# A change to a kernel

A Trainium2 kernel in raw Bass. Each change is traced through the code before it is run; then its result is given, and at the end why.

## The inputs

From the reference program:

~~~python
D_MODEL = 1024
BATCH = 1
SEQ = 512
DEPTH = 2
ATTN_HEAD_DIM = 64
ATTN_HEADS = D_MODEL // 128
ATTN_KV_HEADS = ATTN_HEADS // 4
ROPE_DIM = ATTN_HEAD_DIM // 4
ROPE_THETA = 500000.0
WINDOW = 128
ATTN_BLOCK = 128
MLSTM_HEAD_DIM = 128
MLSTM_HEADS = D_MODEL // 256
MLSTM_CHUNK = 64
CONV_WIDTH = 4
N_EXPERTS = 16
N_GROUPS = 4
EXPERTS_PER_GROUP = N_EXPERTS // N_GROUPS
TOP_K = 2
D_FF_EXPERT = D_MODEL // 2
MOE_BLOCK = 256
EPS = 1e-6
ATTN_Q_W = ATTN_HEADS * ATTN_HEAD_DIM
ATTN_KV_W = ATTN_KV_HEADS * ATTN_HEAD_DIM
MLSTM_W = MLSTM_HEADS * MLSTM_HEAD_DIM
IN_WIDTHS = (ATTN_Q_W, ATTN_KV_W, ATTN_KV_W, 2 * MLSTM_W, MLSTM_W, MLSTM_HEADS, MLSTM_HEADS, MLSTM_W, D_MODEL, D_MODEL)
D_IN = ATTN_Q_W + 2 * ATTN_KV_W + 4 * MLSTM_W + 2 * MLSTM_HEADS + 2 * D_MODEL
kernel_name = "hybrid_swa_mlstm_grouped_moe_trunk"
~~~

The reference program's inputs, by name, type and shape:

~~~text
x: float32 [1, 512, 1024]
c: float32 [1, 1024]
positions: int32 [1, 512]
ada_w: float32 [2, 1024, 6144]
ada_b: float32 [2, 6144]
norm_mix_w: float32 [2, 1024]
norm_ffn_w: float32 [2, 1024]
w_in: float32 [2, 1024, 4872]
b_igate: float32 [2, 4]
b_fgate: float32 [2, 4]
q_norm_w: float32 [2, 64]
k_norm_w: float32 [2, 64]
sinks: float32 [2, 8]
conv_w: float32 [2, 4, 1024]
conv_b: float32 [2, 1024]
mlstm_norm_w: float32 [2, 512]
w_attn_up: float32 [2, 512, 1024]
w_mlstm_up: float32 [2, 512, 1024]
w_out: float32 [2, 1024, 1024]
router_w: float32 [1024, 16]
router_bias: float32 [16]
w_gate: float32 [2, 16, 1024, 512]
w_up: float32 [2, 16, 1024, 512]
w_down: float32 [2, 16, 512, 1024]
~~~

## The kernel

This version passes the check below. Parts that the changes do not touch are left out, as marked.

~~~python
from contextlib import ExitStack
import numpy as np
import concourse.bass as bass
from concourse import mybir
ALU = mybir.AluOpType
ACT = mybir.ActivationFunctionType
F32 = mybir.dt.float32
BF16 = mybir.dt.bfloat16
I32 = mybir.dt.int32
U32 = mybir.dt.uint32
AX = mybir.AxisListType
P = 128
NEG = -1.0e30
THETA = 500000.0
EPS = 1e-6
MB = 64
# ... lines 17 to 30 stand in the diff
    o += [("gates", 0)]
    for m in range(8):
        o += [("mqk", m)]
        if m == 0:
# ... lines 35 to 54 stand in the diff
    o += [("rl", 0), ("lg", 0), ("rank", 0)]
    return {name: n for n, name in enumerate(o)}
def trunk(nc, x, c, positions, ada_w, ada_b, norm_mix_w, norm_ffn_w, w_in, b_igate, b_fgate,
          q_norm_w, k_norm_w, sinks, conv_w, conv_b, mlstm_norm_w, w_attn_up, w_mlstm_up, w_out,
          router_w, router_bias, w_gate, w_up, w_down, out):
    _, S, D = x.shape
    DEPTH = ada_w.shape[0]
    NT = S // P
    KD = D // P
# ... lines 64 to 68 left out
    HM = b_igate.shape[1]
# ... lines 70 to 84 left out
    with ExitStack() as ctx:
        def sb(name, shape, dt=F32):
            return ctx.enter_context(nc.sbuf_tensor(name, shape, dt))
        ring = sb("weight_ring", [P, RING, 4096])
        xs = sb("x_tokens", [P, NT, D])
        regA = sb("regA", [P, NT * D])
        hT = sb("h_features", [P, KD, S])
# ... lines 92 to 95 left out
        merged = sb("merged_features", [P, KD, S])
        xn = regA[:, :].rearrange("p (i d) -> p i d", i=NT)
        qk_rows = regA[:, 0:NT * 768].rearrange("p (i n) -> p i n", i=NT)
        attn_o = regA[:, 0:4 * S].rearrange("p (c t) -> p c t", c=4)
        rstack = regA[:, NT * 896:NT * 896 + S]
        v_rows = regA[:, NT * 768:NT * 768 + NT * P].rearrange("p (i n) -> p i n", i=NT)
# ... lines 102 to 112 left out
        crow = regP[0:KD, 1024 + P:1024 + 2 * P]
        rt = regP[:, 0:1024]
        mqkT = ring[:, 4, :].rearrange("p (m t) -> p m t", m=KD)
        prob = ring[:, 5, 0:2048].rearrange("p (b h n) -> p b h n", b=2, h=4)
        argm = ring[:, 5, 0:2048].rearrange("p (h t) -> p h t", h=HM)
        mo_t = ring[:, 5, 2048:4096].rearrange("p (i n) -> p i n", i=NT)
# ... lines 119 to 126 left out
        xT = mflat[:, 1024:1024 + KD * MB].rearrange("p (k r) -> p k r", k=KD)
# ... lines 128 to 130 left out
        yb = mflat[:, 3072:3584]
        zeros = vaug[:, :, :, :].rearrange("p a b c -> p (a b c)")[:, 0:D]
        rows4 = mflat[0:HM, D:D + 6 * S].rearrange("p (r t) -> p r t", r=6)
        yg = [hT[:, :, :].rearrange("p a b -> p (a b)").rearrange("p (i d) -> p i d", i=NT), xn]
        vflat = vaug[:, :, :, :].rearrange("p a b c -> p (a b c)")
        as8 = lambda ap: ap.rearrange("p (k n) -> p k n", k=KD)
        gate_w = [as8(ring[:, 1, :]), as8(ring[:, 3, :]), hT[:, :, :]]
        up_w = [as8(ring[:, 0, :]), as8(ring[:, 4, :]), as8(regA[:, :])]
        down_w = [[ring[:, 2, D * k:D * k + D] for k in range(FC)],
# ... lines 140 to 146 stand in the diff
            return buf[:, 512 * (n % 2):512 * (n % 2) + 512]
        ident = sb("ident", [P, P])
        ones = sb("ones", [P, P])
        onesb = sb("ones_bf16", [P, P], BF16)
        triu = sb("strictly_before_bf16", [P, P], BF16)
        mask = sb("window_mask", [P, 256])
        maskT = sb("causal_mask_T", [P, P])
        fold = sb("fold16", [P, E])
        cz = sb("c_padded", [P, KD, 32])
        rwz = sb("router_padded", [P, KD, 32])
# ... lines 157 to 166 left out
        A1 = sb("scale1", [P, KD])
        A2 = sb("scale2", [P, KD])
        wmc = sb("mlstm_norm_half", [P, HM])
        g1bc = sb("g1_rows", [P, D])
# ... lines 171 to 174 left out
        wgz = sb("gate_columns_padded", [P, KD, 32])
# ... lines 176 to 189 left out
        ps = [ctx.enter_context(nc.psum_tensor(f"bank{b}", [P, 512], F32)) for b in range(8)]
        pj = ps[0:2]
        att_s = [ps[2], ps[3]]
        att_t = [ps[4], ps[5]]
        mix_sems, moe_sems = [], []
        def lsem(name):
            s = ctx.enter_context(nc.semaphore(name))
            mix_sems.append(s)
            return s
# ... lines 199 to 202 left out
        def gsem(name):
            return ctx.enter_context(nc.semaphore(name))
# ... lines 205 to 209 left out
        head_in = [gsem(f"head_in{n}") for n in range(HEAD_ADA)]
# ... lines 211 to 213 left out
            "head_sq", "head_ask", "head_pow", "head_xn", "head_step"))
        yg_in = [[gsem(f"yg_in{k}_{i}") for i in range(NT)] for k in range(2)]
        w_dn = [gsem(f"w_down{p}") for p in range(BUF)]
        HELD = [len(range(p, E, BUF)) for p in range(BUF)]
        item_in = {n: lsem(f"{n}_in") for n in ("q", "kv", "mqk0", "mqk1", "mv", "mo", "ga0", "ga1", "ya", "yb",
# ... lines 219 to 225 stand in the diff
        pj_ready = lsem("pj_ready")
        pj_free = [lsem("pj_free0"), lsem("pj_free1")]
        dve_step, pow_ask, pow_done = (lsem(n) for n in ("dve_step", "pow_ask", "pow_done"))
        xn_ready, qk_ready, qk_sq = lsem("xn_ready"), lsem("qk_ready"), lsem("qk_sq")
        s_ready, s_read, m_ready, e_ready, p_norm, pt_ready, pt_evac, o_ready, o_evac = (lsem(n) for n in (
            "s_ready", "s_read", "m_ready", "e_ready", "p_norm", "pt_ready", "pt_evac", "o_ready", "o_evac"))
        rows_ready = lsem("rows_ready")
        gates_f, stack_zero = lsem("gates_f"), lsem("stack_zero")
        ma_ready, ma_act, w_ready, mb_ready, ic_ready, c_upd, hm_ready = (lsem(n) for n in (
            "ma_ready", "ma_act", "w_ready", "mb_ready", "ic_ready", "c_upd", "hm_ready"))
        tb_sum, merged_ready, x_upd, ffn_sq = (lsem(n) for n in ("tb_sum", "merged_ready", "x_upd", "ffn_sq"))
        conv_in, conv_z, conv_t = lsem("conv_in"), lsem("conv_z"), lsem("conv_t")
        routed, tables, combined = lsem("routed"), lsem("tables"), esem("combined")
# ... lines 239 to 248 left out
        SLOT = {"q": 3, "kv": 4, "mqk0": 5, "mqk1": 0, "mv": 1, "mo": 2, "ga0": 3, "ga1": 0, "ya": 1, "yb": 2,
                "gb0": 3, "gb1": 0, "wo0": 4, "wo1": 5}
        COLS = {"q": (AQ, 512), "kv": (AK, 256), "mqk0": (MQK, 512), "mqk1": (MQK + 512, 512), "mv": (MV, 512), "mo": (MO, 512),
                "ga0": (GA, 512), "ga1": (GA + 512, 512), "gb0": (GB, 512), "gb1": (GB + 512, 512)}
        def slot(name, k, w):
            return ring[:, SLOT[name], 0:k * w].rearrange("p (k n) -> p k n", k=k)
        def item(l, name):
# ... lines 256 to 261 left out
            return slot(name, 4, D), cols8({"ya": w_attn_up, "yb": w_mlstm_up}[name], l, 0, D)
# ... lines 263 to 266 left out
        def through(eng, name, i):
            eng.wait_ge(pj_ready, GI[(name, i)] + 1)
        def arrived(eng, name):
            eng.wait_ge(item_in[name], 16)
        def ready(eng, name, i=0):
            g = GI[(name, i)]
            eng.wait_ge(pj_ready, g + 1)
            return pj[g % 2], pj_free[g % 2]
        def h1_bank(i, half):
            return ps[4 + 2 * (i % 2) + half]
        def wait_reg(eng, sem, value):
            eng.wait_ge(sem, value)
            eng.sem_inc(passed, 1)
        def wait_head(eng, sem, t, each, k):
            if isinstance(t, int):
# ... lines 282 to 287 stand in the diff
            eng.wait_ge(ada_summed, n + 1)
        def start_layer(eng, l):
            if isinstance(l, int):
                eng.wait_ge(mix_cleared, l + 1)
            else:
# ... lines 293 to 298 left out
        def _(sp):
            def params(l):
# ... lines 301 to 308 left out
                rows(g1bc[:, :], lay(ada_b, l)[:, 2 * D:3 * D].to_broadcast([P, D]))
# ... lines 310 to 330 left out
            sp.dma_start(xs[:, :, :], x.rearrange("a (i p) d -> p (a i) d", p=P)).then_inc(x_in, 16)
            for j in range(1, HEAD_ADA):
# ... lines 333 to 336 left out
            with sp.Fori(0, DEPTH) as l:
                nxt = nc.s_assert_within(l + 1, 1, DEPTH - 1, skip_runtime_bounds_check_because="used where l < DEPTH - 1 only")
                def load_ada(n):
                    ahead, c_ = STREAM[n]
                    src = cols8(ada_w, DEPTH - 1 if ahead else l, 512 * c_, 512)
                    sp.dma_start(ada_home[ADA_SLOT[n]], src).then_inc(ada_in[ADA_SLOT[n]], 16)
# ... lines 343 to 345 left out
                sp.dma_start(xsave.rearrange("(i p) d -> p i d", p=P), xs[:, :, :]).then_inc(x_kept, 16)
                sp.wait_ge(head_sum, HEAD_ADA)
                for name in ("mqk0", "mqk1", "mv", "mo"):
                    load(l, name)
                wait_reg(sp, x_kept, l * 16 + 16)
                load_ada(0)
# ... lines 352 to 361 left out
                through(sp, "mqk", 7)
                load(l, "ga1")
                through(sp, "mv", NT - 1)
                load(l, "ya")
                through(sp, "mo", NT - 1)
                load(l, "yb")
                summed(sp, 0)
                load_ada(1)
                through(sp, "ga", 3)
                load(l, "gb0")
                summed(sp, 1)
                load_ada(2)
                summed(sp, 2)
                load_ada(3)
                through(sp, "ga", 7)
                load(l, "gb1")
                def load_gate(p, e):
                    sp.dma_start(gate_w[p], of(w_gate, l, e)).then_inc(w_gu[p], 16)
                def load_up(p, e):
                    sp.dma_start(up_w[p], of(w_up, l, e)).then_inc(w_gu[p], 16)
                def load_expert(p, e):
                    wait_reg(sp, gu_ready, blocks_through(sp, e - BUF))
                    load_gate(p, e)
# ... lines 385 to 396 stand in the diff
                        load(l, "wo1")
# ... lines 398 to 407 stand in the diff
                load_gate(2, 2)
                sp.wait_ge(xt_ready, 1)
                load_up(2, 2)
                with sp.If(l < DEPTH - 1):
                    sp.wait_ge(x_upd, NT)
# ... lines 413 to 428 left out
                with sp.If(l == DEPTH - 1):
                    for i in range(NT):
                        sp.wait_ge(combined, i + 1)
                        sp.dma_start(out[0, P * i:P * i + P, :], xs[:, i, :]).then_inc(out_done, 16)
            sp.wait_ge(out_done, 16 * NT)
        @block.gpsimd
        def _(pool):
# ... lines 436 to 448 left out
            po.memset(ones[:, :], 1.0)
# ... lines 450 to 481 left out
            with pool.Fori(0, DEPTH) as l:
# ... lines 483 to 489 left out
                for j in range(KD):
                    pool.wait_ge(tb_sum, j + 1)
                    po.tensor_tensor(merged[:, j, :], merged[:, j, :], tb[:, j % 2, :], ALU.add).then_inc(merged_ready, 1)
                def load_down(p, e):
                    if p != 1:
                        po.dma_start(ring[:, (2, 1, 5)[p], :].rearrange("p (k n) -> p k n", k=FC), of(w_down, l, e)).then_inc(w_dn[p], 16)
# ... lines 496 to 498 left out
                through(pool, "yb", 7)
# ... lines 500 to 532 left out
        def _(act):
# ... lines 534 to 538 left out
            ac.activation(cz[:, :, 0], ps[2][:, 0:KD], ACT.Silu).then_inc(act_const, 1)
            def square(t, i):
                ac.activation(head_squares, xs[:, i, :], ACT.Square, accum_out=ss[:, i:i + 1]).then_inc(head_sq, 1)
            def normalise(t, i):
                wait_head(act, head_pow, t, NT, i + 1)
                ac.activation(xn[:, i, :], xs[:, i, :], ACT.Copy, scale=rs[:, i:i + 1]).then_inc(head_xn, 1)
# ... lines 545 to 550 left out
            def head_rows(t):
                for j in range(HEAD_ADA):
                    wait_head(act, head_sum, t, HEAD_ADA, j + 1)
                    if j >= 2:
                        wait_head(act, head_bc, t, HEAD_ADA, j - 1)
# ... lines 556 to 569 left out
            with act.Fori(0, DEPTH) as l:
                for i in range(NT):
                    bank, free = ready(act, "q", i)
# ... lines 573 to 579 left out
                    bank, free = ready(act, "kv", i)
# ... lines 581 to 583 left out
                bank, free = ready(act, "gates")
                act.wait_ge(head_bc, HEAD_ADA)
# ... lines 586 to 588 left out
                def gates_act():
                    bank, free = ready(act, "gsum")
# ... lines 591 to 595 left out
                def conv_act(m):
                    bank, free = ready(act, "mqk", m)
# ... lines 598 to 609 left out
                def qkT_evac(i):
                    bank, free = ready(act, "qT", i)
                    ac.activation(qkT[:, 0:4, P * i:P * i + P], bank[:, :].rearrange("p (c t) -> p c t", c=4), ACT.Copy).then_inc(free, 1)
                    bank, free = ready(act, "kT", i)
# ... lines 614 to 629 left out
                def att_o(u):
                    n = u // HKV
                    act.wait_ge(o_ready, u // 2 + 1)
                    for g in range(HKV):
                        o4 = ps[6][64 * g:64 * g + 64, :].rearrange("p (a b t) -> p b a t", a=2, b=2)
# ... lines 635 to 637 left out
                for s in range(16):
# ... lines 639 to 642 left out
                    elif s < 12:
# ... lines 644 to 646 left out
                        bank, free = ready(act, "mv", i)
                        ac.activation(vaug[:, i, :, 0:DM], bank[:, :].rearrange("p (h n) -> p h n", h=HM), ACT.Copy).then_inc(free, 1)
                    else:
                        i = s - 12
                        bank, free = ready(act, "mo", i)
# ... lines 652 to 667 left out
                bank, free = ready(act, "rT")
# ... lines 669 to 672 left out
                def m_act_a(u):
# ... lines 674 to 678 left out
                    ac.activation(ke[:, u % 2, :], ps[b][:, 0:P], ACT.Copy, scale=colR[:, c_, 2, h:h + 1])
                    ac.activation(ex[:, u % 2, :], argm[:, h, P * c_:P * c_ + P], ACT.Exp, bias=colR[:, c_, 0, h:h + 1]).then_inc(ma_act, 1)
                def m_act_b(u):
                    c_, h = u // HM, u % HM
                    act.wait_ge(mb_ready, u + 1)
                    if c_ > 0:
                        if u >= HM + 2:
                            act.wait_ge(c_upd, u - 1)
                        ac.activation(icb[:, u % 2, :], ps[4 + u % 2][:, 256:256 + DM + 1], ACT.Copy,
# ... lines 688 to 690 left out
                for j in range(8):
                    bank, free = ready(act, "ga", j)
# ... lines 693 to 698 left out
                for j in range(8):
                    bank, free = ready(act, "gb", j)
# ... lines 701 to 703 left out
                for i in range(NT):
# ... lines 705 to 707 left out
                    ac.activation(squares, xs[:, i, :], ACT.Square, accum_out=ss[:, 4 + i:5 + i]).then_inc(ffn_sq, 1)
                for k in range(1, KD, 2):
                    bank, free = ready(act, "h2T", k)
                    ac.activation(hT[:, k, :], bank[:, :], ACT.Identity, scale=A2[:, k:k + 1],
                                  bias=modc[:, 24 + k:25 + k]).then_inc(free, 1)
                bank, free = ready(act, "rl")
                act.wait_ge(ffn_sq, NT)
                ac.activation(small[:, 0:512], bank[:, :], ACT.Copy).then_inc(free, 1)
                bank, free = ready(act, "lg")
# ... lines 717 to 721 left out
                def xt_act():
                    for k in range(0, KD, 2):
                        last = ac.activation(xT[:, k, :], ps[2][:, MB * k:MB * k + MB], ACT.Identity,
# ... lines 725 to 728 left out
                def silu_():
                    ac.activation(hsil[64:P, :], ps[3][0:64, :], ACT.Silu).then_inc(sil_ready, 1)
                def h_evac():
                    ac.activation(hxT[:, :, :].rearrange("p k r -> p (k r)"), ps[4][:, 0:FC * MB], ACT.Copy).then_inc(ht_evac, 1)
                def store_rows(b):
                    wait_reg(act, y_taken, b + 2)
                    for h in range(2):
                        act.dma_start(xd[bass.ds(b * MB, MB), 512 * h:512 * h + 512], yb[64 * h:64 * h + 64, :]).then_inc(y_out, 16)
# ... lines 737 to 778 left out
        def _(pe):
            te = nc.tensor
            pe.wait_ge(const_in, 16 * 4)
            pe.wait_ge(pool_const, 2)
            te.transpose(ps[2][:, 0:KD], crow, ident[0:KD, 0:KD]).then_inc(c_cols, 1)
            pe.wait_ge(act_const, 3)
            pe.wait_ge(dve_const, 3)
            def column_sums(bank, rows):
                for q in range(4):
                    ins = te.matmul(bank[:, q:q + 1], rows[:, P * q:P * q + P], ones[:, 0:1], start=True, stop=True)
                return ins
            def param_columns(t):
                wait_head(pe, params_in, t, 14 * 16, 14 * 16)
                te.transpose(ps[2][:, 0:P], prm[:, :], ident[:, :]).then_inc(param_cols, 1)
            def head_mods():
                for j in range(HEAD_ADA + 1):
                    if j < HEAD_ADA:
# ... lines 796 to 799 left out
                        for k in range(KD):
                            g = k % 4
                            ins = te.matmul(pj[j % 2][32 * g:32 * g + 32, :], cz[:, k, :], w[:, k, :], start=(k < 4), stop=(k >= 4))
                        ins.then_inc(head_sum, 1)
                    if j >= 1:
# ... lines 805 to 807 left out
                        column_sums(ps[2 + (j - 1) % 2], mrow[:, (j - 1) % 2, :]).then_inc(head_bc, 1)
# ... lines 809 to 812 left out
            with pe.Fori(0, DEPTH) as l:
                start_layer(pe, l)
                def take(name, i=0):
                    g = GI[(name, i)]
                    if g >= 2:
                        pe.wait_ge(pj_free[g % 2], g // 2)
# ... lines 819 to 830 stand in the diff
                        pe.wait_ge(h1_low, i - 1)
                        pe.wait_ge(h1_high, i - 1)
                    for k in range(KD):
                        ins = te.transpose(h1_bank(i, k // 4)[:, P * (k % 4):P * (k % 4) + P], xn[:, i, P * k:P * k + P], ident[:, :])
                        if k % 4 == 3:
                            ins.then_inc(h1_ready, 1)
                def token_group(name, i, w):
                    arrived(pe, name)
                    bank = take(name, i)
                    wv = slot(name, 8, w)
                    for k in range(KD):
                        ins = te.matmul(bank[:, 0:w], hT[:, k, P * i:P * i + P], wv[:, k, :], start=(k == 0), stop=(k == KD - 1))
                    ins.then_inc(pj_ready, 1)
                def feature_group(name, m, rhs, kn, w):
                    part = name if w == D else f"{name}{m // (w // P)}"
                    arrived(pe, part)
                    bank = take(name, m)
                    wv = slot(part, kn, w)
                    c0 = P * (m % (w // P))
                    for k in range(kn):
                        ins = te.matmul(bank[:, :], wv[:, k, c0:c0 + P], rhs[:, k, :], start=(k == 0), stop=(k == kn - 1))
                    ins.then_inc(pj_ready, 1)
# ... lines 853 to 862 left out
                bank = take("gates")
                for k in range(KD):
                    g = k % 4
                    ins = te.matmul(bank[32 * g:32 * g + 32, :], wgz[:, k, :], hT[:, k, :], start=(k < 4), stop=(k >= 4))
                ins.then_inc(pj_ready, 1)
                def qk_transposes(i):
                    pe.wait_ge(qk_ready, i + 1)
                    for name, c0, n in (("qT", 0, 4), ("kT", 4, 2)):
                        bank = take(name, i)
                        for m in range(n):
                            ins = te.transpose(bank[:, P * m:P * m + P], qk_rows[:, i, P * (c0 + m):P * (c0 + m) + P], ident[:, :])
                        ins.then_inc(pj_ready, 1)
                def att_scores(u):
                    n, g = u // HKV, u % HKV
                    if u == 0:
                        pe.wait_ge(head_read, HEAD_ADA + 1)
# ... lines 879 to 883 left out
                    for h in range(4):
# ... lines 885 to 889 left out
                        if n:
                            ins = te.matmul(bank[:, o:o + 256], q, qkT[r:r + 64, 4 + g, P * (n - 1):P * (n + 1)], start=True, stop=True)
                        else:
                            ins = te.matmul(bank[:, o + P:o + 256], q, qkT[r:r + 64, 4 + g, 0:P], start=True, stop=True)
                    ins.then_inc(s_ready, 1)
                def att_ptrans(u):
# ... lines 896 to 899 left out
                    for kb in range(0 if n else 1, 2):
                        for h in range(4):
                            ins = te.transpose(att_t[kb][:, P * h:P * h + P], prob[:, u % 2, h, P * kb:P * kb + P], ident[:, :])
                    ins.then_inc(pt_ready, 1)
                def att_out(u):
# ... lines 905 to 908 left out
                    for kb in range(0 if n else 1, 2):
                        for g in range(HKV):
                            ins = te.matmul(ps[6][64 * g:64 * g + 64, :], v_rows[:, n - 1 + kb, 64 * g:64 * g + 64], pT[:, g, kb, :],
                                            start=(kb == 0 or n == 0), stop=(kb == 1))
                    ins.then_inc(o_ready, 1)
                for s in range(16):
                    if s < 8:
                        feature_group("mqk", s, hT, 8, 512)
                        if s == 0:
                            pe.wait_ge(gates_f, 1)
                            te.matmul(take("gsum")[0:36, :], fold36[:, :], gate_parts, start=True, stop=True).then_inc(pj_ready, 1)
                    elif s < 12:
                        token_group("mv", s - 8, 512)
                    else:
                        token_group("mo", s - 12, 512)
# ... lines 924 to 932 left out
                bank = take("rT")
                for i in range(NT):
                    ins = te.transpose(bank[:, P * i:P * i + P], rstack[:, P * i:P * i + P], ident[:, :])
                ins.then_inc(pj_ready, 1)
                for h in range(HM):
                    bank = take("mubc", h)
                    te.matmul(bank[:, :], ident[0:HM, h:h + 1].to_broadcast([HM, P]), rows4[:, 5, :], start=True, stop=True).then_inc(pj_ready, 1)
                bank = take("dec")
                for h in range(HM):
                    ins = te.matmul(bank[:, 4 * h:4 * h + 4], ident[0:HM, h:h + 1].to_broadcast([HM, P]), g16[:, 24:28], start=True, stop=True)
                ins.then_inc(pj_ready, 1)
                pe.wait_ge(pj_free[GI[("mo", NT - 1)] % 2], GI[("mo", NT - 1)] // 2 + 1)
# ... lines 945 to 947 left out
                def m_a(u):
# ... lines 949 to 954 left out
                    te.transpose(ps[b][:, 0:P], kf, ident[:, :])
                    te.matmul(ps[b][:, P:2 * P], kf, mqkT[:, h, P * c_:P * c_ + P], start=True, stop=True).then_inc(ma_ready, 1)
                def m_b(u):
                    c_, h = u // HM, u % HM
                    pe.wait_ge(w_ready, u + 1)
                    pe.wait_ge(ma_act, u + 1)
                    if u >= 2:
                        pe.wait_ge(c_upd, u - 1)
                    ins = te.matmul(ps[4 + u % 2][:, 0:DM + 1], wS[:, u % 2, :], vaug[:, c_, h, :], start=True, stop=True)
# ... lines 964 to 969 stand in the diff
                for j in range(8):
                    feature_group("ga", j, hT, 8, 512)
                    for u in (2 * j, 2 * j + 1):
                        m_a(u)
# ... lines 974 to 984 stand in the diff
                    bank = take("hmT", i)
                    for h in range(HM):
                        ins = te.transpose(bank[:, P * h:P * h + P], mo_t[:, i, P * h:P * h + P], ident[:, :])
                    ins.then_inc(pj_ready, 1)
                for j in range(8):
                    if j >= 2:
                        feature_group("gb", j, hT, 8, 512)
                    if j == 0:
# ... lines 993 to 1005 stand in the diff
                                            slot(f"wo{k // 4}", 4, D)[:, k % 4, 512 * h:512 * h + 512], start=(k == 0), stop=(k == KD - 1))
                        ins.then_inc(pj_ready, 1)
                pe.wait_ge(xn_ready, NT)
                for k in range(KD):
                    bank = take("h2T", k)
                    for i in range(NT):
                        ins = te.transpose(bank[:, P * i:P * i + P], xn[:, i, P * k:P * k + P], ident[:, :])
                    ins.then_inc(pj_ready, 1)
                g = GI[("h2T", KD - 1)]
                pe.wait_ge(pj_free[g % 2], g // 2 + 1)
                pe.wait_ge(pj_free[1 - g % 2], (g - 1) // 2 + 1)
                bank = take("rl")
                for k in range(KD):
                    g = k % 4
                    ins = te.matmul(bank[32 * g:32 * g + 32, :], rwz[:, k, :], hT[:, k, :], start=(k < 4), stop=(k >= 4))
                ins.then_inc(pj_ready, 1)
                g = GI[("rl", 0)]
                pe.wait_ge(pj_free[g % 2], g // 2 + 1)
                bank = take("lg")
                for i in range(NT):
                    ins = te.matmul(bank[:, E * i:E * i + E], small[:, P * i:P * i + P], fold[:, :], start=True, stop=True)
                ins.then_inc(pj_ready, 1)
                pe.wait_ge(routed, 1)
                bank = take("rank")
                for i in range(NT):
                    for j in range(i):
                        te.matmul(bank[:, E * i:E * i + E], onesb[:, :], Mb[:, j, :], start=(j == 0), stop=False)
                    te.matmul(bank[:, E * i:E * i + E], triu[:, :], Mb[:, i, :], start=(i == 0), stop=True)
                for j in range(NT):
                    ins = te.matmul(bank[:, E * NT:E * NT + E], onesb[:, :], Mb[:, j, :], start=(j == 0), stop=(j == NT - 1))
                ins.then_inc(pj_ready, 1)
                pe.wait_ge(tables, 1)
                nb = te.value_load(tabs[0:1, 47:48], min_val=E, max_val=MAXB)
                start_experts(pe, l)
                nb1 = te.value_load(tabs[0:1, 48:49], min_val=E - 1, max_val=MAXB - 1)
                def x_transposes(p):
                    for k in range(KD):
                        ins = te.transpose(ps[(2, 6)[k % 2]][:, MB * k:MB * k + MB], xg[p][:, P * k:P * k + P],
                                           ident[MB * p:MB * p + MB, MB * p:MB * p + MB])
                    ins.then_inc(xt_ready, 1)
                def gate_up(p):
                    for k in range(KD):
                        for part in range(2):
                            w = (gate_w, up_w)[part][p]
                            ins = te.matmul(ps[3][64 * part:64 * part + 64, :], xT[:, k, :], w[:, k, :], start=(k == 0), stop=(k == KD - 1))
                    ins.then_inc(gu_ready, 1)
                def h_transposes(b):
                    wait_reg(pe, hx_ready, b + 1)
                    for k in range(FC):
                        ins = te.transpose(ps[4][:, MB * k:MB * k + MB], hx[:, P * k:P * k + P], ident[0:MB, 0:MB])
                    ins.then_inc(ht_ready, 1)
                def down(p):
                    for k in range(FC):
                        for half in range(2):
                            ins = te.matmul(ps[5][64 * half:64 * half + 64, :], hxT[:, k, :], down_w[p][k][:, 512 * half:512 * half + 512],
# ... lines 1061 to 1082 left out
                with pe.Fori(0, nb1) as b:
                    e1 = te.value_load(tabs[0:1, bass.ds(b + 1, 1)], min_val=0, max_val=E - 1)
                    e0 = te.value_load(tabs[0:1, bass.ds(b, 1)], min_val=0, max_val=E - 1)
# ... lines 1086 to 1107 left out
        def _(dve):
# ... lines 1109 to 1154 left out
            def head_cols(t):
                wait_head(dve, param_cols, t, 1, 1)
                hlink(ve.tensor_copy(pc[:, :], ps[2][:, 0:P]))
# ... lines 1158 to 1163 left out
            for j in range(HEAD_ADA):
                dve.wait_ge(head_bc, j + 1)
                hlink(ve.tensor_copy(modc[:, 4 * j:4 * j + 4], ps[2 + j % 2][:, 0:4]))
# ... lines 1167 to 1169 left out
            def h1_evac(i):
                dve.wait_ge(h1_ready, 2 * i + 2)
                for k in range(4, KD):
# ... lines 1173 to 1178 left out
            with dve.Fori(0, DEPTH) as l:
                n = [0]
                asks = [0]
                def link(ins):
                    n[0] += 1
                    ins.then_inc(dve_step, 1)
                    dve.wait_ge(dve_step, n[0])
                def ask_power():
                    asks[0] += 1
                    ve.sem_inc(pow_ask, 1)
# ... lines 1189 to 1208 stand in the diff
                    ada_there(dve, n)
                    acc, w = sum_buf(n), ada_home[ADA_SLOT[n]]
                    for k in range(KD)[part]:
                        if k == 0:
                            link(ve.tensor_scalar(acc, w[:, 0, :], cz[:, 0, 0:1], None, ALU.mult))
                        else:
                            link(ve.scalar_tensor_tensor(acc, w[:, k, :], cz[:, k, 0:1], acc, ALU.mult, ALU.add))
                    if part.stop == KD:
                        ve.sem_inc(ada_summed, 1)
# ... lines 1218 to 1247 left out
                bank, free = ready(dve, "gsum")
# ... lines 1249 to 1298 left out
                def gate_rows():
# ... lines 1300 to 1303 left out
                    ch = [slice(P * i, P * i + P) for i in range(NT)]
                    for t in ch:
                        ins = ve.tensor_tensor_scan(b_[:, t], ones[0:HM, :], lf[:, t], 0.0, ALU.mult, ALU.add)
# ... lines 1307 to 1345 left out
                for h in range(HM):
                    bank, free = ready(dve, "mubc", h)
# ... lines 1348 to 1350 left out
                bank, free = ready(dve, "dec")
                link(ve.tensor_copy(decb[:, :, :].rearrange("p h c -> p (h c)"), bank[:, 0:16]))
                ve.sem_inc(free, 1)
                def m_w(u):
# ... lines 1355 to 1358 left out
                    ve.scalar_tensor_tensor(wS[:, u % 2, :], ps[2 + u % 2][:, P:2 * P], KSCALE, ex[:, u % 2, :], ALU.mult, ALU.mult).then_inc(w_ready, 1)
                def m_state(u):
                    c_, h = u // HM, u % HM
                    dve.wait_ge(mb_ready, u + 1)
                    if c_ == 0:
                        ins = ve.tensor_copy(num[:, h, :], ps[4 + u % 2][:, 0:DM + 1])
                    else:
                        dve.wait_ge(ic_ready, u - HM + 1)
                        ins = ve.tensor_tensor(num[:, h, :], ps[4 + u % 2][:, 0:DM + 1], icb[:, u % 2, :], ALU.add)
                    link(ins)
                    kv = ps[6 + u % 2][:, 0:DM + 1]
                    if c_ == 0:
                        link(ve.tensor_scalar(cst[:, h, :], kv, KSCALE, None, ALU.mult))
# ... lines 1372 to 1377 stand in the diff
                    link(ve.scalar_tensor_tensor(fin[:, 0:4], den, -1.0, den, ALU.mult, ALU.max))
                    link(ve.tensor_tensor(fin[:, 0:4], fin[:, 0:4], colR[:, c_, 3, :], ALU.max))
                    link(ve.reciprocal(fin[:, 0:4], fin[:, 0:4]))
                    hv = num[:, :, 0:DM]
                    link(ve.tensor_tensor(hv, hv, fin[:, 0:4].unsqueeze(2).to_broadcast([P, HM, DM]), ALU.mult))
# ... lines 1383 to 1387 left out
                    mo = mo_t[:, c_, :].rearrange("p (h n) -> p h n", h=HM)
                    link(ve.tensor_scalar(mo, mo, 1.0, None, ALU.add))
                    link(ve.tensor_tensor(mo, mo, hv, ALU.mult))
                    ve.tensor_tensor(mo, mo, fin[:, 8:12].unsqueeze(2).to_broadcast([P, HM, DM]), ALU.mult).then_inc(hm_ready, 1)
                ve.memset(fin[:, :], 0.0)
                for j in range(8):
                    for u in (2 * j, 2 * j + 1):
                        m_w(u)
                        if u >= 1:
                            m_state(u - 1)
                            if u % HM == 0:
                                m_finish(u // HM - 1)
                    bank, free = ready(dve, "ya", j)
# ... lines 1401 to 1412 stand in the diff
                    ve.tensor_tensor(hmT[:, :, P * i:P * i + P], bank[:, :].rearrange("p (h t) -> p h t", h=HM),
                                     wmc[:, :].unsqueeze(2).to_broadcast([P, HM, P]), ALU.mult).then_inc(free, 1)
                for j in range(8):
                    bank, free = ready(dve, "yb", j)
                    g = GI[("gb", j)]
                    dve.wait_ge(pj_free[g % 2], g // 2 + 1)
                    link(ve.scalar_tensor_tensor(tb[:, j % 2, :], tb[:, j % 2, :], 1.0, bank[:, :], ALU.add, ALU.mult))
                    ve.sem_inc(free, 1)
# ... lines 1421 to 1427 stand in the diff
                        bank, free = ready(dve, "wo", 2 * i + h)
                        link(ve.scalar_tensor_tensor(regP[:, 0:512], bank[:, :], 0.5, g1bc[:, 512 * h:512 * h + 512], ALU.mult, ALU.mult))
# ... lines 1430 to 1435 stand in the diff
                    ve.tensor_scalar(xn[:, i, :], xs[:, i, :], rs[:, 4 + i:5 + i], None, ALU.mult).then_inc(xn_ready, 1)
                for k in range(0, KD, 2):
                    bank, free = ready(dve, "h2T", k)
                    ve.tensor_scalar(hT[:, k, :], bank[:, :], A2[:, k:k + 1], modc[:, 24 + k:25 + k], ALU.mult, ALU.add).then_inc(free, 1)
                g = GI[("lg", 0)]
# ... lines 1441 to 1487 left out
                bank, free = ready(dve, "rank")
# ... lines 1489 to 1495 left out
                link(ve.tensor_tensor_scan(cum, ones[:, 0:E], nbk, 0.0, ALU.mult, ALU.add))
# ... lines 1497 to 1528 left out
                def xt_dve():
                    for k in range(1, KD, 2):
                        last = ve.tensor_scalar(xT[:, k, :], ps[6][:, MB * k:MB * k + MB], A2[:, k:k + 1], modc[:, 24 + k:25 + k], ALU.mult, ALU.add)
                    last.then_inc(xt_evac_d, 1)
                def y_row():
                    ve.tensor_tensor(yb, ps[5][:, :], g2bc[:, :], ALU.mult).then_inc(y_taken, 1)
# ... lines 1535 to 1539 left out
                ve.tensor_tensor(hx, ps[3][64:P, :], hsil[64:P, :], ALU.mult).then_inc(hx_ready, 1)
                dve.wait_ge(xt_ready, 2)
                xt_dve()
                with dve.Fori(0, nb1) as b:
                    dve.wait_ge(sil_ready, b + 2)
                    dve.wait_ge(ht_ready, b + 1)
                    ve.tensor_tensor(hx, ps[3][64:P, :], hsil[64:P, :], ALU.mult).then_inc(hx_ready, 1)
# ... lines 1547 to 1554 left out
                def combine(k, i):
                    dve.wait_ge(yg_in[k][i], l * 16 + 16)
                    hlink(ve.scalar_tensor_tensor(xs[:, i, :], yg[k][:, i, :], wsel[:, k, i:i + 1], xs[:, i, :], ALU.mult, ALU.add))
# ... lines 1558 to 1596 left out
~~~

## The check

Each version is built for the chip and then run in the instruction-level simulator with its race detector on. The run must end, and the outputs must be finite and agree with the reference within bounds. A version can fail by a data race, a semaphore race, a deadlock, NaN or inf, wrong values, a read of memory that it has not written, or a refusal by the build. The simulator fills memory that was never written with NaN and refuses most reads of bytes that still belong to an earlier tile.

## Change 1, to the kernel above

~~~diff
--- before.py
+++ after.py
@@ -17,14 +17,10 @@
 RING = 6
 BUF = 3
 HEAD_ADA = 4
-STREAM = [(0, c) for c in range(HEAD_ADA, 12)] + [(1, c) for c in range(HEAD_ADA)]
-N_HALVED = 4
-ADA_AT = {("ya", 2): 0, ("ya", 4): 1, ("ya", 6): 2, ("gb", 0): 3, ("yb", 0): 4, ("yb", 1): 5, ("yb", 2): 6, ("yb", 3): 7,
-          ("yb", 4): 8, ("yb", 5): 9, ("yb", 6): 10, ("yb", 7): 11}
-ADA_SLOT = ("x", "x", "x", "x", "A", "x", "A", "x", "A", "x", "A", "x")
+STREAM = [(0, 6), (0, 7), (0, 8), (0, 9), (0, 4), (0, 5), (0, 10), (0, 11)] + [(1, c) for c in range(HEAD_ADA)]
+N_HALVED = 3
+ADA_SLOT = ("x", "x", "x", "x", "A", "x", "A", "x", "A", "x", "A", 1)
 def group_order(NT, NH, HM):
-    def sums(name, i):
-        return [("ada", ADA_AT[name, i])] if (name, i) in ADA_AT else []
     o = []
     for i in range(NT):
         o += [("q", i), ("kv", i)]
@@ -35,20 +31,19 @@
             o += [("gsum", 0)]
         if 1 <= m <= NT:
             o += [("qT", m - 1), ("kT", m - 1)]
-        o += sums("mqk", m)
     for i in range(NT):
-        o += [("mv", i)] + sums("mv", i)
+        o += [("mv", i)]
     for i in range(NT):
-        o += [("mo", i)] + sums("mo", i)
+        o += [("mo", i)]
     o += [("rT", 0)] + [("mubc", h) for h in range(HM)] + [("dec", 0)]
     for j in range(8):
-        o += [("ga", j), ("ya", j)] + sums("ya", j)
-    o += [("gb", 0)] + sums("gb", 0) + [("gb", 1)]
+        o += [("ga", j), ("ya", j)]
+    o += [("gb", 0), ("gb", 1)]
     o += [("hmT", i) for i in range(NT)]
     for j in range(8):
         if j >= 2:
             o += [("gb", j)]
-        o += [("yb", j)] + sums("yb", j)
+        o += [("yb", j)]
     for i in range(NT):
         o += [("wo", 2 * i), ("wo", 2 * i + 1)]
     o += [("h2T", k) for k in range(8)]
@@ -140,7 +135,7 @@
                   [regB[:, D * k:D * k + D] for k in range(FC - 1)] + [vflat[:, 0:D]],
                   [ring[:, 5, D * k:D * k + D] for k in range(FC)]]
         head_w = [as8(ring[:, 0, :]), as8(ring[:, 1, :]), as8(ring[:, 2, :]), hT[:, :, :]]
-        ada_home = {"x": as8(xs[:, :, :].rearrange("p i d -> p (i d)")), "A": as8(regA[:, :])}
+        ada_home = {"x": as8(xs[:, :, :].rearrange("p i d -> p (i d)")), "A": as8(regA[:, :]), 1: as8(ring[:, 1, :])}
         mrow = regU[:, 0:1024].rearrange("p (b n) -> p b n", b=2)
         def sum_buf(n):
             buf = regU if n < N_HALVED else regP
@@ -219,7 +214,7 @@
                                                 "gb0", "gb1", "wo0", "wo1")}
         x_kept = gsem("x_kept_out")
         ada_in = {at: lsem(f"ada_in_{at}") for at in ada_home}
-        ada_summed = lsem("ada_summed")
+        ada_summed, ada_total, ada_read = lsem("ada_summed"), lsem("ada_total"), lsem("ada_read")
         xg_in, y_out = [esem("xg_in0"), esem("xg_in1")], esem("y_out")
         g2_in, x_back = gsem("g2_in"), gsem("x_back")
         h1_ready, h1_low, h1_high = (lsem(n) for n in ("h1_ready", "h1_low", "h1_high"))
@@ -282,6 +277,8 @@
                 eng.wait_ge(sem, t * each + k)
             else:
                 wait_reg(eng, sem, t * each + k)
+        def ada_bank(n):
+            return ps[6][:, 256:512] if n < N_HALVED else ps[2 + n % 2][:, :]
         def ada_there(eng, n):
             eng.wait_ge(ada_in[ADA_SLOT[n]], 16 * ADA_SLOT[:n + 1].count(ADA_SLOT[n]))
         def summed(eng, n):
@@ -385,12 +382,12 @@
                     load_up(p, e)
                 through(sp, "ya", 7)
                 load_ada(4)
+                load_ada(11)
                 summed(sp, 3)
                 load_ada(5)
-                load_gate(0, 0)
                 through(sp, "hmT", NT - 1)
                 load(l, "wo0")
-                for n in range(6, len(STREAM)):
+                for n in range(6, len(STREAM) - 1):
                     summed(sp, n - 2)
                     load_ada(n)
                     if n == 7:
@@ -398,10 +395,12 @@
                     if n == 9:
                         through(sp, "gb", 3)
                         load_gate(1, 1)
-                summed(sp, len(STREAM) - 1)
+                summed(sp, 9)
                 sp.dma_start(xs[:, :, :], xsave.rearrange("(i p) d -> p i d", p=P)).then_inc(x_back, 16)
                 through(sp, "gb", 7)
                 load_up(0, 0)
+                summed(sp, len(STREAM) - 1)
+                load_gate(0, 0)
                 through(sp, "wo", 2 * NT - 1)
                 load_up(1, 1)
                 sp.wait_ge(pj_ready, GI[("rl", 0)] + 1)
@@ -819,12 +818,13 @@
                     return pj[g % 2]
                 def mod_sum(n):
                     summed(pe, n)
-                    bank = take("ada", n)
+                    if n >= 2:
+                        pe.wait_ge(ada_read, n - 1)
                     if STREAM[n][1] in (4, 5, 10, 11):
-                        ins = te.matmul(bank[:, :], ones[:, :], sum_buf(n), start=True, stop=True)
+                        ins = te.matmul(ada_bank(n), ones[:, :], sum_buf(n), start=True, stop=True)
                     else:
-                        ins = column_sums(bank, sum_buf(n))
-                    ins.then_inc(pj_ready, 1)
+                        ins = column_sums(ada_bank(n), sum_buf(n))
+                    ins.then_inc(ada_total, 1)
                 def h1_transposes(i):
                     wait_reg(pe, head_xn, l * NT + i + 1)
                     if i >= 2:
@@ -964,6 +964,8 @@
                     if c_ > 0:
                         pe.wait_ge(c_upd, u - HM + 1)
                         ins = te.matmul(ps[4 + u % 2][:, 256:256 + DM + 1], mqkT[:, h, P * c_:P * c_ + P], cst[:, h, :], start=True, stop=True)
+                    if u % HM == 0 and 1 <= u // HM <= N_HALVED:
+                        mod_sum(u // HM - 1)
                     if c_ < NT - 1:
                         ins = te.matmul(ps[6 + u % 2][:, 0:DM + 1], ke[:, u % 2, :], vaug[:, c_, h, :], start=True, stop=True)
                     ins.then_inc(mb_ready, 1)
@@ -974,11 +976,8 @@
                         if u >= 1:
                             m_b(u - 1)
                     feature_group("ya", j, attn_o, 4, D)
-                    if ("ya", j) in ADA_AT:
-                        mod_sum(ADA_AT["ya", j])
                 m_b(15)
                 feature_group("gb", 0, hT, 8, 512)
-                mod_sum(ADA_AT["gb", 0])
                 feature_group("gb", 1, hT, 8, 512)
                 for i in range(NT):
                     pe.wait_ge(hm_ready, i + 1)
@@ -993,13 +992,15 @@
                         for g in (GI[("hmT", NT - 1)], GI[("hmT", NT - 2)]):
                             pe.wait_ge(pj_free[g % 2], g // 2 + 1)
                     feature_group("yb", j, hmT, 4, D)
-                    mod_sum(ADA_AT["yb", j])
+                    mod_sum(N_HALVED + j)
                 pe.wait_ge(merged_ready, 8)
                 for i in range(NT):
                     for h in range(2):
                         if h == 0 and i == 0:
                             arrived(pe, "wo0")
                             arrived(pe, "wo1")
+                        if i == 1 and h == 0:
+                            mod_sum(len(STREAM) - 1)
                         bank = take("wo", 2 * i + h)
                         for k in range(KD):
                             ins = te.matmul(bank[:, :], merged[:, k, P * i:P * i + P],
@@ -1189,20 +1190,21 @@
                     dve.wait_ge(pow_done, asks[0])
                 def mod_chunk(n):
                     ahead, j = STREAM[n]
-                    bank, free = ready(dve, "ada", n)
+                    dve.wait_ge(ada_total, n + 1)
+                    bank = ada_bank(n)
                     if ahead:
                         link(ve.tensor_copy(modn[:, 4 * j:4 * j + 4], bank[:, 0:4]))
                     elif j in (4, 5):
                         h = j - 4
-                        link(ve.tensor_tensor(g1bc[:, 512 * h:512 * h + 512], bank[:, :], g1bc[:, 512 * h:512 * h + 512], ALU.add))
+                        link(ve.tensor_tensor(g1bc[:, 512 * h:512 * h + 512], bank, g1bc[:, 512 * h:512 * h + 512], ALU.add))
                     elif j in (10, 11):
                         r = 64 * (j - 10)
                         wait_reg(dve, g2_in, l * 32 + 32)
                         link(ve.tensor_tensor(g2bc[r:r + 64, :], bank[r:r + 64, :], g2bc[r:r + 64, :], ALU.add))
                     else:
                         link(ve.tensor_copy(modc[:, 4 * j:4 * j + 4], bank[:, 0:4]))
-                    ve.sem_inc(free, 1)
-                    if j == 9:
+                    ve.sem_inc(ada_read, 1)
+                    if not ahead and j == 9:
                         link(ve.tensor_tensor(modc[:, 24:40], modc[:, 24:40], pc[:, 84:100], ALU.add))
                         link(ve.scalar_tensor_tensor(A2[:, :], modc[:, 32:40], 1.0, pc[:, 8:16], ALU.add, ALU.mult))
                 def sum_ada(n, part=slice(0, KD)):
@@ -1372,6 +1374,8 @@
                     elif c_ < NT - 1:
                         link(ve.tensor_scalar(cst[:, h, :], cst[:, h, :], decb[:, h, c_:c_ + 1], None, ALU.mult))
                         link(ve.scalar_tensor_tensor(cst[:, h, :], kv, KSCALE, cst[:, h, :], ALU.mult, ALU.add))
+                    if u % HM == 0 and 1 <= u // HM <= N_HALVED:
+                        mod_chunk(u // HM - 1)
                     ve.sem_inc(c_upd, 1)
                 def m_finish(c_):
                     den = num[:, :, DM]
@@ -1401,12 +1405,10 @@
                     g = GI[("ga", j)]
                     dve.wait_ge(pj_free[g % 2], g // 2 + 1)
                     ve.scalar_tensor_tensor(merged[:, j, :], merged[:, j, :], 1.0, bank[:, :], ALU.add, ALU.mult).then_inc(free, 1)
-                    sum_ada(j // 2, slice(0, 4) if j % 2 == 0 else slice(4, KD))
-                    if ("ya", j) in ADA_AT:
-                        mod_chunk(ADA_AT["ya", j])
+                    if j // 2 < N_HALVED:
+                        sum_ada(j // 2, slice(0, 4) if j % 2 == 0 else slice(4, KD))
                 m_state(15)
                 m_finish(NT - 1)
-                mod_chunk(ADA_AT["gb", 0])
                 sum_ada(N_HALVED)
                 for i in range(NT):
                     bank, free = ready(dve, "hmT", i)
@@ -1421,7 +1423,7 @@
                     ve.sem_inc(tb_sum, 1)
                     if N_HALVED + 1 + j < len(STREAM):
                         sum_ada(N_HALVED + 1 + j)
-                    mod_chunk(ADA_AT["yb", j])
+                    mod_chunk(N_HALVED + j)
                 wait_reg(dve, x_back, l * 16 + 16)
                 for i in range(NT):
                     for h in range(2):
@@ -1430,6 +1432,8 @@
                         ve.sem_inc(free, 1)
                         link(ve.tensor_tensor(xs[:, i, 512 * h:512 * h + 512], xs[:, i, 512 * h:512 * h + 512], regP[:, 0:512], ALU.add))
                     ve.sem_inc(x_upd, 1)
+                    if i == 0:
+                        mod_chunk(len(STREAM) - 1)
                     dve.wait_ge(ffn_sq, i + 1)
                     link(ve.tensor_scalar(ss[:, 4 + i:5 + i], ss[:, 4 + i:5 + i], 1.0 / D, EPS, ALU.mult, ALU.add))
                     ask_power()
~~~

### Trace

1. Hunks in order.
- `STREAM`, `N_HALVED = 3`, `ADA_SLOT` (last entry now `1`): columns reordered to 6,7,8,9,4,5,10,11, then ahead 0..3. `ADA_AT` goes.
- `group_order`: all `("ada", n)` groups leave the `pj` order, so every later `GI` shifts.
- `ada_home` gains key 1, ring slot 1.
- New semaphores `ada_total`, `ada_read`, plus `ada_in_1`, all `lsem`.
- `ada_bank(n)`: `ps[6][:, 256:512]` for n<3, else `ps[2 + n % 2]`.
- SP: `load_ada(11)` after `ya` 7; `load_gate(0, 0)` moves behind `summed(11)`; x restore waits for `summed(9)`.
- PE: `mod_sum` uses `ada_bank`; calls sit in `m_b(4)`, `m_b(8)`, `m_b(12)`, after each `yb`, and before `wo` 2.
- DVE: `mod_chunk` waits `ada_total` and increments `ada_read`; calls sit in `m_state(4/8/12)`, after each `yb`, and after `wo` i=0.

2. Are all twelve sums formed and consumed once, in order? DVE: j=0..5 of the ya loop give sums 0,1,2 by halves; `sum_ada(N_HALVED)` gives 3; the yb loop gives 4+j, so 4..11. Chunks: 0,1,2 in `m_state`, 3+j = 3..10, then 11. PE has the same sequence. `ada_summed` therefore reaches n+1 exactly when sum n is complete, since halves increment it only at `part.stop == KD`.

3. Can `m_b(4)` hang on `summed(pe, 0)`? It is issued at PE j=2, u=5. Sum 0 finishes at DVE j=1 after `ya` 1, which PE issued earlier, so it does not depend on `m_b(4)`. `m_b(8)` is at j=4, with sum 1 finished at j=3; `m_b(12)` is at j=6, with sum 2 finished at j=5. DVE `m_state(4)` then waits `ada_total` 1, supplied by `m_b(4)`, whose own needs (`w_ready` 5, `ma_act` 5, `c_upd` 3, then `c_upd` 1) are all earlier in DVE order. No cycle there.

4. Does `mod_sum(0)` meet a reader of bank 6? u=4,8,12 are even, so the state product also belongs to `ps[6]`. Its last reader before `m_b(u)` is `m_state(u-2)`; `pe.wait_ge(c_upd, u - 1)` covers it, because `c_upd` rises after the linked reads. `m_state(u-1)` may be running, but reads banks 5 and 7. After the write, DVE reads columns 256..259 inside `m_state(u)` before `ve.sem_inc(c_upd, 1)`, while PE, at u=4 and 8 and after the `ke` product of `m_b(u)`, next touches bank 6 in `m_b(u+2)`, which needs `c_upd` u+1. Thus the read is fenced on both sides.

5. At u=4 and 8 the `ke` matmul follows in the same bank with `start=True`. Per the Trainium skill's PSUM page, that clears accumulate bits over the bank and leaves the data. The four column sums are complete single matmuls, so nothing later accumulates on them.

6. At u=12, `c_` is 3, so no `ke` product is issued. `ins` in `m_b` remains the `cst` matmul, issued before `mod_sum(2)`; `mod_sum` has its own local `ins`. `mb_ready` may then rise before the column sums, but `mod_chunk(2)` has its own wait `ada_total` 3, carried by the last column matmul. PE writes bank 6 no more in this phase, as u=14 has no state product.

7. Banks 2 and 3 for n≥3: are the mLSTM scores still being read? `mod_sum(3)` follows `m_b(15)`, which waited `w_ready` 16 and `ma_act` 16; these mark the DVE and ScalarE reads of `ps[2]` and `ps[3]`. Reuse: `mod_sum(n)` waits `ada_read` n-1, i.e. chunk n-2 read. n=5 needs 4, chunks 0..3; n=11 needs 10, chunk 9. The `ada_read` increment follows the linked copy. The later users, `x_transposes` and `gate_up`, come after `pe.wait_ge(tables, 1)` on tables formed later in the DVE stream than chunk 11.

8. Sum buffers: 0,1,2 use `regU` halves 0,1,0. Sum 2 starts at DVE j=4 after chunk 0 (j=2). Sum 3 uses `regP[:, 512:1024]`, sum 4 the lower half, sum 5 the upper after chunk 3. Sum 3 now writes the upper half somewhat earlier than any sum did; it follows `m_state(15)` and `m_finish`, with PE and ScalarE mLSTM operands consumed. The full alias list of `regP` is left out. During `wo` i=0 DVE overwrites only `regP[:, 0:512]`, sum 10, already consumed by chunk 10; sum 11 lies above it. Intact until PE reads it.

9. Tail cycle? DVE after `wo` 0 and 1 waits `ada_total` 12. PE issues `wo` 0, `wo` 1, then `mod_sum(11)`, needing `ada_summed` 12 (yb j=7) and `ada_read` 10. Both precede the DVE wait. `take("wo", 2)` comes after, so it holds nothing back.

10. Stream homes. x: 0,1,2,3,5,7,9, counts 1..7; A: 4,6,8,10; slot 1: 11, count 1. SP loop n=6..10 waits `summed(n-2)`, the previous tenant each time (6 after 4, 7 after 5, 10 after 8). `load_ada(5)` waits `summed(3)`. `summed(9)` frees `xs`, and sums 10 and 11 read `regA` and ring slot 1. `xn` in `regA` is written by DVE after sum 10.

11. Ring slot 1: `ya` occupied it; `through(sp, "ya", 7)` precedes `load_ada(11)`. The next writer is `load_gate(0, 0)`, behind `summed(11)`. Pool's `load_down` uses slots 2 and 5. `w_gu[0]` now receives up before gate; the exact wait is in left-out lines, but `gate_up` consumes both weights at k=0, and both loads still raise the same semaphore.

12. SP hang? `through("gb", 3)` at n=9 precedes `load_ada(10)`, needed by DVE at yb j=6; PE issues `gb` 3 at j=3. `through("gb", 7)` precedes `load_gate(0,0)`, needed only by experts. `load_ada(4)` is needed after hmT; `ya` 7 needs nothing of it. It drains.

13. Values. Columns 6,7,8 land in `modc[:, 24:36]` before chunk 3 (column 9) adds `pc` and forms `A2`. `g1bc` gets columns 4,5 at n=4,5, before `wo`. `g2bc` columns 10,11 stay n=6,7. `not ahead` changes nothing, since ahead columns are 0..3.

14. Removed `take("ada")` waits: did they order anything else? `take` and `ready` recompute from `GI`; the hmT evacuations have explicit waits at j==0, `merged_ready` guards `wo`, and both banks are awaited before `rl`. DVE waits on `ga` and `gb` frees by their own index. Each bank's frees stay sequential, because every `take` needs the previous one.

15. Operands: `ada_bank` yields slices, and column slicing of them is ordinary. The 512-column fp32 matmul fills one bank. Only VectorE reads these banks, with one PSUM input each. The new semaphores are in `mix_sems`, and their waits finish before the expert phase.

16. No fault found. The riskiest new access is the column sum into bank 6 amid the mLSTM pipeline, closed by `pe.wait_ge(c_upd, u - 1)` and by the chunk standing before `ve.sem_inc(c_upd, 1)`. Remaining doubt is in left-out aliases of `regP` and in the shifted `GI`. The forecast is a pass.

Verdict before the run: it passes the check (chance of passing: 86 in 100).

### Result

The version passed the check. It also gave the right result on a Trainium2 chip.

## Why change 1 passed

A near version failed with a data race:

~~~text
PsumBankConflict: PSUM bank conflict (core 0): DVE READ(bank6) and the earlier PE WRITE(bank6) both use PSUM bank 6, partitions 0-31, and nothing orders them: the earlier instruction is PE instruction #484 and engine DVE is only synchronized with PE instructions through #476.
Prior Instruction I-2261 :  PE Matmult out=[dt.float32@bank6_set+259:[[512, 128], [1, 1]]] in=[dt.float32@ones_set:[[128, 128], [1, 1]], dt.float32@regU_set+384:[[1032, 128], [1, 128]]] start_tensor_calc=True stop_tensor_calc=True tile_size=(128, 128) tile_position=(0, 0)  update:S[ada_total]++1
[cut]
~~~

From that version to this one (the hunks that bear on the fault; 7 others are left out):

~~~diff
--- before.py
+++ after.py
@@ -19,8 +19,6 @@
 HEAD_ADA = 4
 STREAM = [(0, 6), (0, 7), (0, 8), (0, 9), (0, 4), (0, 5), (0, 10), (0, 11)] + [(1, c) for c in range(HEAD_ADA)]
-N_HALVED = 4
-ADA_AT = {("ya", 2): 0, ("ya", 4): 1, ("ya", 6): 2, ("gb", 0): 3, ("yb", 0): 4, ("yb", 1): 5, ("yb", 2): 6, ("yb", 3): 7,
-          ("yb", 4): 8, ("yb", 5): 9, ("yb", 6): 10, ("yb", 7): 11}
-ADA_SLOT = ("x", "x", "x", "x", "A", "x", "A", "x", "A", "x", "A", "x")
+N_HALVED = 3
+ADA_SLOT = ("x", "x", "x", "x", "A", "x", "A", "x", "A", "x", "A", 1)
 def group_order(NT, NH, HM):
     o = []
@@ -281,5 +279,5 @@
                 wait_reg(eng, sem, t * each + k)
         def ada_bank(n):
-            return ps[6 + n % 2][:, 256:512] if n < N_HALVED else ps[2 + n % 2][:, :]
+            return ps[6][:, 256:512] if n < N_HALVED else ps[2 + n % 2][:, :]
         def ada_there(eng, n):
             eng.wait_ge(ada_in[ADA_SLOT[n]], 16 * ADA_SLOT[:n + 1].count(ADA_SLOT[n]))
@@ -965,4 +965,6 @@
                         pe.wait_ge(c_upd, u - HM + 1)
                         ins = te.matmul(ps[4 + u % 2][:, 256:256 + DM + 1], mqkT[:, h, P * c_:P * c_ + P], cst[:, h, :], start=True, stop=True)
+                    if u % HM == 0 and 1 <= u // HM <= N_HALVED:
+                        mod_sum(u // HM - 1)
                     if c_ < NT - 1:
                         ins = te.matmul(ps[6 + u % 2][:, 0:DM + 1], ke[:, u % 2, :], vaug[:, c_, h, :], start=True, stop=True)
@@ -975,9 +977,6 @@
                             m_b(u - 1)
                     feature_group("ya", j, attn_o, 4, D)
-                    if ("ya", j) in ADA_AT:
-                        mod_sum(ADA_AT["ya", j])
                 m_b(15)
                 feature_group("gb", 0, hT, 8, 512)
-                mod_sum(ADA_AT["gb", 0])
                 feature_group("gb", 1, hT, 8, 512)
                 for i in range(NT):
@@ -1374,4 +1375,6 @@
                         link(ve.tensor_scalar(cst[:, h, :], cst[:, h, :], decb[:, h, c_:c_ + 1], None, ALU.mult))
                         link(ve.scalar_tensor_tensor(cst[:, h, :], kv, KSCALE, cst[:, h, :], ALU.mult, ALU.add))
+                    if u % HM == 0 and 1 <= u // HM <= N_HALVED:
+                        mod_chunk(u // HM - 1)
                     ve.sem_inc(c_upd, 1)
                 def m_finish(c_):
@@ -1403,10 +1406,8 @@
                     dve.wait_ge(pj_free[g % 2], g // 2 + 1)
                     ve.scalar_tensor_tensor(merged[:, j, :], merged[:, j, :], 1.0, bank[:, :], ALU.add, ALU.mult).then_inc(free, 1)
-                    sum_ada(j // 2, slice(0, 4) if j % 2 == 0 else slice(4, KD))
-                    if ("ya", j) in ADA_AT:
-                        mod_chunk(ADA_AT["ya", j])
+                    if j // 2 < N_HALVED:
+                        sum_ada(j // 2, slice(0, 4) if j % 2 == 0 else slice(4, KD))
                 m_state(15)
                 m_finish(NT - 1)
-                mod_chunk(ADA_AT["gb", 0])
                 sum_ada(N_HALVED)
                 for i in range(NT):
~~~

The tightest place is bank 6 in the mLSTM phase. `m_b(u)` writes its state product to `ps[6 + u % 2]`, and `m_state(u)` reads it once `mb_ready` reaches u+1.

In the near version `mod_sum(0)` stood after `feature_group("ya", 2, ...)`, behind `m_b(4)`. The message fits this: four ya matmuls and four column sums follow #476 and end at #484. Column 259, `regU_set+384` and `S[ada_total]++1` mark the last column sum of an even n. DVE had likely passed `mb_ready` of `m_b(4)` and was reading `kv` in `m_state(4)`; the printed part does not name the read.

Now `mod_sum(u // HM - 1)` stands inside `m_b`, and `pe.wait_ge(c_upd, u - 1)` has already retired `m_state(u-2)`. At u=4 and 8 the `ke` matmul behind it carries `mb_ready`, so the `kv` read follows the sum. At u=12 neither a `ke` product nor a `kv` read exists, and `mod_chunk` waits for `ada_total`. The chunk precedes `ve.sem_inc(c_upd, 1)`, which `m_b(u+2)` needs. `m_state(u-1)` uses banks 5 and 7, and `ada_bank` now keeps n<3 in bank 6.

The deciding rule comes from the message and the PSUM page: two engines on one bank and quadrant need an order, even at disjoint columns.

The trace in hindsight. The forecast was right. Steps 4 to 6 decided it: banks 5 and 7 for the neighbour, `c_upd` on both sides, and the u=12 case recount correctly. They never name the order that the near version lacked: the sum stands before the `ke` matmul that carries `mb_ready`, so the `kv` read of `m_state(u)` comes after it.

Step 15 is false in "Only VectorE reads these banks": ScalarE reads `ps[2]` in `xt_act` and `ps[3]` in `silu_`, in the expert phase that step 7 places later.

Steps 8 and 11 rested on left-out lines, the `regP` aliases and the `w_gu[0]` wait. The passing run settles both for the checker, and the chip gave the right result.

To carry over. When a matmul is moved into a PSUM bank that a software pipeline shares, check each other engine's read of the whole bank, not only of its columns. Where the two share a quadrant, the new write must come before the increment that releases that read, or after a wait that shows the read is finished.
